# A change to a kernel

A Trainium2 kernel in raw Bass. Each change is traced through the code before it is run; then its result is given, and at the end why.

## The inputs

From the reference program:

~~~python
D_MODEL = 1024
BATCH = 1
SEQ = 1024
DEPTH = 1
GRID_W = 64
N_MIXERS = 3
HEAD_DIM = 64
D_FF = 4 * D_MODEL
D_PLE = 256
NA_HEADS = D_MODEL // HEAD_DIM
NA_KH_MAX = 8
NA_KW = 16
GQA_HEADS = D_MODEL // HEAD_DIM
GQA_KV_HEADS = GQA_HEADS // 4
GQA_GROUP = GQA_HEADS // GQA_KV_HEADS
Q_BLOCK = 128
ROPE_THETA = 10000.0
ML_HEADS = 8
ML_DV = D_MODEL // ML_HEADS
ML_DQK = ML_DV // 2
ML_CHUNK = 64
N_A = (DEPTH + N_MIXERS - 1) // N_MIXERS
N_B = (DEPTH + N_MIXERS - 2) // N_MIXERS
N_C = DEPTH // N_MIXERS
DN_ALPHA = (2 * DEPTH) ** 0.25
DN_BETA = (8 * DEPTH) ** -0.25
EPS = 1e-6
kernel_name = 'hybrid_natten_gqa_mlstm_encoder'
~~~

The reference program's inputs, by name, type and shape:

~~~text
x: float32 [1, 1024, 1024]
p: float32 [1, 1, 1024, 256]
na_w_qkv: float32 [1, 1024, 3072]
na_rpb: float32 [1, 16, 15, 31]
na_w_o: float32 [1, 1024, 1024]
gq_w_qkv: float32 [0, 1024, 1536]
gq_q_norm: float32 [0, 64]
gq_k_norm: float32 [0, 64]
gq_w_o: float32 [0, 1024, 1024]
ml_w_in: float32 [0, 1024, 3104]
ml_b_gates: float32 [0, 32]
ml_norm_g: float32 [0, 1024]
ml_w_o: float32 [0, 1024, 1024]
ln1_g: float32 [1, 1024]
ln1_b: float32 [1, 1024]
w_ff1: float32 [1, 1024, 4096]
w_ff2: float32 [1, 4096, 1024]
ln2_g: float32 [1, 1024]
ln2_b: float32 [1, 1024]
w_ple_gate: float32 [1, 1024, 1024]
w_ple_proj: float32 [1, 256, 1024]
~~~

## The kernel

This version passes the check below. Parts that the changes do not touch are left out, as marked.

~~~python
from contextlib import ExitStack
import numpy as np
import concourse.bass as bass
from concourse import mybir
P = 128
D = 1024
T = 1024
HEAD = 64
HEADS = D // HEAD
PAIRS = HEADS // 2
GRID_W = 64
ROWS = T // GRID_W
# ... lines 13 to 29 left out
K_, Q_ = range(2)
# ... lines 31 to 34 left out
TURN, LOW, WEIGH = 2, 3, 4
STEPS = PAIRS * UNITS + WEIGH + 1
# ... lines 37 to 42 left out
V_TILES = 2 * GROUPS
V_COUNTS = 4
# ... lines 45 to 47 left out
QUARTER = GROUPS // 2
# ... lines 49 to 64 left out
LN_LOAD_STEP = (11, 13)
# ... lines 66 to 83 left out
def pv_units_at(s):
    out = []
    for h in range(2):
        for k in range(GROUPS):
            if s == GROUPS * h + min(k + 1, GROUPS - 1) + WEIGH:
                out.append((h, k))
    return out
def out_low_at(j, s):
    steps = {(h, b): GROUPS * h + WEIGH + (8 if b else 5) for h in range(2) for b in range(2)}
    if j == PAIRS - 1:
        steps[1, 1] = GROUPS + WEIGH + 7
# ... lines 95 to 99 left out
def pieces_at(steps, g):
    return [(kind, jn, i) for jn in range(1, PAIRS) for kind in steps for i, step in enumerate(steps[kind])
# ... lines 102 to 107 left out
def aligned(at):
    return (at + 31) // 32 * 32
def build_program(nc, x, p, w_qkv, rpb, w_o, ln1_g, ln1_b, w_ff1, w_ff2, ln2_g, ln2_b, w_gate, w_proj, mask, out):
    with ExitStack() as ctx:
        S = Shared()
        S.raw_at = aligned(nc.sbuf_base)
        S.raw = ctx.enter_context(nc.sbuf_tensor("weight_raw", [P, 4, D], F32))
        S.ident = ctx.enter_context(nc.sbuf_tensor("identity", [P, P], F32))
        S.act_at = aligned(nc.sbuf_base)
        S.act = [ctx.enter_context(nc.sbuf_tensor(f"act_T_{n}", [P, KC, T], F32R)) for n in ("hi", "lo")]
        S.free_at = aligned(nc.sbuf_base)
        KB = 1024
        S.x1_tile = nc.alloc_sbuf_tensor_at("x1_tile", [P, 2, D], F32, offset=S.free_at + 96 * KB)
        S.gate_w = [[nc.alloc_sbuf_tensor_at(f"gate_w_{n}{i}", [P, D], F32R, offset=S.free_at + place * KB)
                     for i, place in enumerate(places)]
                    for n, places in (("hi", (80, 88, 64, 68)), ("lo", (84, 92, 76, 72)))]
        S.ps = [ctx.enter_context(nc.psum_tensor(f"bank{i}", [P, HALF], F32)) for i in range(8)]
        S.oT = nc.dram_tensor("attention_T", [PAIRS, P, T], F32).ap()
        S.v_parts = nc.dram_tensor("v_parts", [PAIRS, P, GROUPS, 2, 2, HEAD], F32)
        S.rpb_rows = nc.dram_tensor("rpb_rows", [GC, HEADS, DR, 3 * GC], F32).ap()
        S.k_first = nc.dram_tensor("first_k", [2, P, T], F32)
        S.q_first = nc.dram_tensor("first_q", [2, P, HALF], F32)
        S.rpb_stored = ctx.enter_context(nc.semaphore("rpb_rows_stored_and_mask_in"))
        S.raw_in, S.wo_in, S.ff_in = ([ctx.enter_context(nc.semaphore(f"{n}_raw_in{i}")) for i in range(4)]
                                      for n in ("qkv", "w_o", "mlp"))
        S.x1 = nc.dram_tensor("x_after_attention", [GROUPS, P, D], F32).ap()
        S.x1T = nc.dram_tensor("x1_transposed", [2, 2, P, KC // 2, HALF], F32).ap()
        S.gated = nc.dram_tensor("gate", [GROUPS, P, D], F32).ap()
        S.embedded = nc.dram_tensor("ple_embedding", [GROUPS, P, D], F32).ap()
        S.y0 = nc.dram_tensor("residual_and_ple", [GROUPS, P, D], F32).ap()
        S.hid = nc.dram_tensor("hidden_combinations", [len(PRODUCTS), UNITS1, P, HALF], F32).ap()
        S.out_stored = ctx.enter_context(nc.semaphore("out_stored"))
        S.embed_stored = [ctx.enter_context(nc.semaphore(f"embed_stored{i}")) for i in range(3)]
        S.wo_hi, S.wo_lo = (ctx.enter_context(nc.semaphore(f"{m}_then_w_o_{n}_done"))
                            for m, n in (("v_operand_sums", "hi"), ("v_block_summed", "lo")))
        S.x1_stored = [ctx.enter_context(nc.semaphore(f"x1_stored{i}")) for i in range(2)]
        S.x11 = nc.alloc_sbuf_tensor_at("x1_T_B11", [P, KC // 2, HALF], F32, offset=S.free_at + 56 * KB)[:, :, :]
        S.whole = [nc.alloc_sbuf_tensor_at(f"x1_T_whole{q}", [P, KC // 2, P], F32, offset=at)[:, :, :]
                   for q, at in enumerate((S.free_at + 120 * KB, S.free_at + 124 * KB - 128))]
        S.x1T_stored = ctx.enter_context(nc.semaphore("x1_T_stored"))
        S.y_full, S.y_free, S.x1_ready, S.x1_turned, S.x1_copied, S.x1_lo, S.gate_hi, S.gate_lo = (
            ctx.enter_context(nc.semaphore(n)) for n in ("y_full", "y_free", "x1_ready", "x1_turned", "x1_T_copied",
                                                         "x1_T_lo_done", "gate_w_hi_done", "gate_w_lo_done"))
        S.block = ctx.enter_context(nc.Block())
        with ExitStack() as first:
            S.w_at = aligned(nc.sbuf_base)
# ... lines 154 to 170 left out
def load_rows(sp, S, slot, a, row, rows=1, cols=D, column=0):
# ... lines 172 to 198 left out
            k = 4 * q + i
            mm = nc.tensor.transpose(x1_T_tile(S, t, q)[:, i * P:(i + 1) * P],
                                     S.x1_tile[:, t % 2, k * P:(k + 1) * P], S.ident[:, :])
        mm.then_inc(S.x1_turned, 1)
def x1_high(nc, act, S, t):
    for q in range(2):
        turned = x1_T_tile(S, t, q)[:, :].rearrange("p (i t) -> p i t", i=4)
        act.wait_ge(S.x1_turned, 2 * t + (q + 1))
        if x1_has_parts(t, q):
            nc.scalar.activation(S.act[0][:, 4 * q:4 * q + 4, t * P:(t + 1) * P], turned, ACT.Copy).then_inc(S.x1_copied, 1)
        if t:
            act.wait_ge(S.x1T_stored, 32 * t)
        nc.scalar.activation(S.whole[q], turned, ACT.Copy).then_inc(S.x1_copied, 1)
def x1_low(nc, dve, S, t):
    for q in range(2):
        if x1_has_parts(t, q):
            dve.wait_ge(S.x1_copied, x1_copies(t, q))
            nc.vector.tensor_tensor(S.act[1][:, 4 * q:4 * q + 4, t * P:(t + 1) * P],
                                    x1_T_tile(S, t, q)[:, :].rearrange("p (i t) -> p i t", i=4),
                                    S.act[0][:, 4 * q:4 * q + 4, t * P:(t + 1) * P].bitcast(F32),
                                    ALU.subtract).then_inc(S.x1_lo, 1)
def store_whole(sp, S, t):
    for q in range(2):
        sp.wait_ge(S.x1_copied, x1_copies(t, q))
        sp.dma_start(S.x1T[q, t // 4][:, :, t % 4 * P:(t % 4 + 1) * P], S.whole[q]).then_inc(S.x1T_stored, 16)
def store_x1(sp, S, t):
    sp.wait_ge(S.x1_ready, 2 * t + 2)
    sp.dma_start(S.x1[t], S.x1_tile[:, t % 2, :]).then_inc(S.x1_stored[t % 2], 16)
def broadcast_row(a):
    return bass.AP(a.tensor, a.offset, [[0, P], [1, D]])
def half_statistics(nc, row, stats, h, chain):
    nc.vector.bn_stats(stats[:, h, :], row[:, h * HALF:(h + 1) * HALF]).then_inc(chain, 1)
def layer_norm_start(nc, dve, stats, mv, chain, at):
    dve.wait_ge(chain, at + 2)
    nc.vector.memset(mv[:, 5:6], 0.0)
    nc.vector.bn_aggr(mv[:, 0:2], stats[:, :, :]).then_inc(chain, 1)
    dve.wait_ge(chain, at + 3)
    nc.vector.tensor_scalar_add(mv[:, 2:3], mv[:, 1:2], EPS).then_inc(chain, 1)
def layer_norm_finish(nc, dve, row, mv, gain, shift, chain, at, deviation, count, ready):
    tiled = row.rearrange("p (k t) -> p k t", t=P)
    nc.vector.scalar_tensor_tensor(out=tiled, in0=tiled, scalar=mv[:, 0:1], in1=gain, op0=ALU.subtract, op1=ALU.mult)\
        .then_inc(chain, 1)
    dve.wait_ge(deviation, count)
    nc.vector.reciprocal(mv[:, 4:5], mv[:, 3:4]).then_inc(chain, 1)
    dve.wait_ge(chain, at + 6)
    for h in range(2):
        cols = slice(h * HALF, (h + 1) * HALF)
        part = row[:, cols].rearrange("p (k t) -> p k t", t=P)
        nc.vector.scalar_tensor_tensor(out=part, in0=part, scalar=mv[:, 4:5], in1=shift[:, h * KC // 2:(h + 1) * KC // 2, :],
                                       op0=ALU.mult, op1=ALU.add).then_inc(ready, 1)
def attention(nc, S, x, w_qkv, rpb, mask, w_o, p, w_proj, ln_g, ln_b, w_gate):
    with ExitStack() as ctx:
        def sb(name, shape, dt=F32):
            return ctx.enter_context(nc.sbuf_tensor(name, shape, dt))
        def sem(name):
            return ctx.enter_context(nc.semaphore(name))
        pair_places = [aligned(nc.sbuf_base)]
        q_at = pair_places[0]
        q_st = sb("q_hi_lo", [P, 2, 2, T], F32R)
        k_st = []
        for n in ("hi", "lo"):
            pair_places.append(aligned(nc.sbuf_base))
            k_st.append(sb(f"k_{n}_twice", [P, 2, 2, T], F32R))
        second_at = [place + 2 * 4 * T for place in pair_places]
        embed_at = aligned(nc.sbuf_base)
        embed_out_tile = sb("embedding_place", [P, T])
        v_at = aligned(nc.sbuf_base)
        v_cat = sb("v_hi_lo", [P, 2, GROUPS, 2, 2, HEAD], F32R)
        bias_at = aligned(nc.sbuf_base)
        bias_in = sb("bias_in", [P, 2, ROWS, 3 * GC])
        inner_at = aligned(nc.sbuf_base)
        bias_inner = sb("bias_inner", [P, 2, NB])
        bias_full = sb("bias_full", [P, 2, NB])
        col_mask = sb("column_mask", [P, NB])
        score_at = aligned(nc.sbuf_base)
        score = sb("negated_scores", [P, 2, NB])
        nmax = sb("negated_max", [P, 4])
        total = sb("exp_total", [P, 4])
        recip = sb("total_reciprocal", [P, 4])
        spare = sb("spare", [P, 2])
# ... lines 279 to 284 stand in the diff
        proj_free = sem("proj_free")
        proj_hi = sem("proj_hi_done")
        bias_loaded = [sem(f"bias_loaded{h}") for h in range(2)]
        w_added = sem("w_v_added")
        bias_ready = sem("bias_ready")
        score_full = sem("score_full")
        score_done = sem("score_done")
        exp_done = sem("exp_done")
        recip_done = sem("x_sum_3_then_recip_done")
        prob_ready = sem("prob_ready")
        k_doubled = sem("k_doubled")
        v_full = sem("v_full")
        v_hi = sem("v_hi_done")
        v_lo = sem("v_lo_done")
        turned = sem("tile_turned")
        turned_hi = sem("tile_hi_done")
        turned_lo = sem("tile_lo_done")
        pv_done = sem("pv_done")
        low_done = sem("out_low_done")
        out_done = sem("out_done")
        out_stored, embed_stored = S.out_stored, S.embed_stored
        v_stored = ple_in = [sem(f"v_stored_then_ple_raw_in{i}") for i in range(V_COUNTS)]
        proj_w_hi = v_copied = sem("v_product_copied_then_w_proj_hi_done")
        proj_w_lo = s1_sum = sem("w_v_sum_1_then_w_proj_lo_done")
        p_turned = sem("p_turned")
        p_hi = x_raw = sem("x_raw_copied_then_p_hi_done")
        p_lo = t1_sum = sem("x_sum_1_then_p_lo_done")
        embed_full = sem("embed_full")
        embed_out = sem("embed_out")
        v_in = early_in = [sem(f"v_in_then_attention_early_in{t}") for t in range(2)]
        second_in = ln_in = sem("second_x_chunk_in_then_ln1_in")
        o_in = [sem(f"attention_tile_in{i}") for i in range(2)]
        tile_x_in = [sem(f"x_tile_in{i}") for i in range(2)]
        wo_hi, wo_lo = S.wo_hi, S.wo_lo
        v_operand_sum, v_sum = wo_hi, wo_lo
        early_hi = t_hi = sem("x_sum_hi_then_attention_early_hi_done")
        early_lo = t_lo = sem("x_sum_lo_then_attention_early_lo_done")
        o_hi = sem("attention_hi_done")
        o_lo = sem("attention_lo_done")
        y_full, y_free = S.y_full, S.y_free
        chain = sem("ln1_chain")
        deviation = sem("ln1_deviation")
        x1_ready, x1_stored = S.x1_ready, S.x1_stored
        chunk_in = [sem(f"chunk_in{k}") for k in range(4)]
        x_first_in, w_first_in = S.raw_in[3], S.raw_in[2]
        first_hi, first_lo = sem("first_w_v_hi_done"), sem("first_w_v_lo_done")
        first_step = sem("zeros_and_first_copy_done")
        ident_step = sem("identity_and_bias_place_step")
        x_turned = sem("x_turned")
        x_hi = sem("x_hi_done")
        x_lo = sem("x_lo_done")
        x3_sum = w_sums = recip_done
        block = S.block
        def at(name, shape, offset, dt=F32):
            return nc.alloc_sbuf_tensor_at(name, shape, dt, offset=offset)
        BLOCK = 4 * KC2 * HALF
        def raw_and_low(name, shape, offset):
# ... lines 342 to 350 stand in the diff
        x_sum_hi = [at(f"x_sum_hi{i}", [P, KC2, HALF], pair_places[1] + i * BLOCK, F32R) for i in range(2)]
        w_v_hi = [at(f"w_v_hi{i}", [P, KC2, HALF], place, F32R) for i, place in enumerate((q_at + BLOCK, S.w_at))]
        w11, w12, w_sum3, w_sum1 = (raw_and_low(f"w_v{n}", [P, KC2, HALF], place) for n, place in
                                    (("11", S.raw_at), ("12", S.raw_at + BLOCK), ("_sum3", S.w_at + BLOCK),
                                     ("_sum1", pair_places[2] + BLOCK)))
        w_sum2, w_sum4, w22 = w11, w12, w_sum1
        w11_lo = at("w_v11_low", [P, KC2, HALF], pair_places[1], F32R)
        w_kq = [raw_and_low(f"first_w_{n}", [P, KC, P], place) for n, place in (("k", S.w_at + BLOCK), ("q", prob_at))]
        w_kq_hi = [at(f"first_w_{n}_hi", [P, KC, P], place + BLOCK // 2, F32R)
                   for n, place in (("k", S.w_at + BLOCK), ("q", prob_at))]
        v_first = [at(f"v_product1_{i}", [P, HALF], place)[:, :] for i, place in
                   enumerate([inner_at + 4 * HALF * i for i in range(QUARTER - 1)] + [score_at])]
        v_five = at("v_product5", [P, QUARTER, HALF], prob_at + BLOCK)
        v_one_six = at("v_products1_6", [P, QUARTER, HALF], prob_at)
        x_part = {1: lambda part, k: S.act[part][:, k, 0:HALF], 2: lambda part, k: S.act[part][:, KC2 + k, 0:HALF],
                  3: lambda part, k: S.act[part][:, KC2 + k, HALF:T],
                  5: lambda part, k: (x_sum_hi[0], x_sum1[1])[part][:, k, :],
                  6: lambda part, k: x_sum42[1][:, k, HALF:T] if part else x_sum_hi[1][:, k, :],
                  7: lambda part, k: (x_sum_hi[0], x_sum3[1])[part][:, k, :],
                  4: lambda part, k: x_sum42[1][:, k, 0:HALF] if part else x_sum_hi[1][:, k, :]}
        x_sum_raw = {5: lambda k: x_sum1[0][:, k, :], 6: lambda k: x_sum42[0][:, k, HALF:T],
                     7: lambda k: x_sum3[0][:, k, :], 4: lambda k: x_sum42[0][:, k, 0:HALF]}
        w_raw = {1: w11[0], 2: w12[0], 5: w_sum1[0], 6: w_sum2[0], 7: w_sum3[0], 3: w_sum4[0], 4: w22[0]}
        w_low = {1: w11_lo, 2: w12[1], 5: w_sum1[1], 6: w_sum2[1], 7: w_sum3[1], 3: w_sum4[1], 4: w22[1]}
        def w_high(p):
            return w_v_hi[V_PRODUCTS.index(p) % 2]
        def v_done(p, i):
            return QUARTER * V_PRODUCTS.index(p) + i + 1
        def w_parts(p, k):
            return V_PARTS.index((p, k)) + 1
        def first_w_parts(kind, i):
            return V_PARTS.index((kind - 2, i)) + 1
        def x_sum_parts(p, k):
            return KC2 * V_SUMS.index(p) + k + 1
        def v_place_of(n):
            return v_place[n if n < 3 else (0, 3, 1, 2)[(n - 3) % 4]]
        def v_place_free(n):
            if n < 3:
                return v_stored[n], 16
            before = n - 3 if n == 3 else n - 4
            return v_stored[before % V_COUNTS], v_stores(before % V_COUNTS, before // V_COUNTS + 1)
        def v_stores(i, count=V_TILES // V_COUNTS):
            return 16 * (count + (i < len(AHEAD_GROUPS)))
        def v_tile_of(n):
            c, th = V_BLOCKS[n // QUARTER]
            return c, QUARTER * th + n % QUARTER
        KB = 1024
        wo_places = [pair_places[0], pair_places[1], pair_places[2], v_at, second_at[0], second_at[1]]
        wo_late = [at(f"w_o_{n + 2}", [P, 2, D], place, F32R) for n, place in enumerate(wo_places)]
        o_raw = at("attention_tile", [P, 2, KC, P], second_at[2])
        xin = at("x_tile", [P, 2, D], S.free_at + 112 * KB)
        o_part = [at(f"attention_tile_{n}", [P, 2, KC, P], place, F32R)
                  for n, place in (("hi", S.raw_at), ("lo", S.free_at + 104 * KB))]
        x1 = S.x1_tile
        stats, mv = sb("ln1_stats", [P, 2, 2, 6]), sb("ln1_mean_var", [P, 2, 8])
        act_raw = [at(f"act_places_{i}", [P, KC, T], S.act_at + 32 * KB * i) for i in range(2)]
        def wo(part, n):
            return S.w[part][:, n, :, :].rearrange("p k n -> p (k n)") if n < 2 else wo_late[n - 2][:, part, :]
        def early_raw(t):
            return act_raw[t][:, :, HALF:HALF + P]
        gain, shift = (act_raw[i][:, :, T - P:T] for i in range(2))
        def early_part(part, t):
            return S.act[part][:, :, HALF + (t + 1) * P:HALF + (t + 2) * P]
        TILES = [(t, t % 2, t // 2) for t in range(GROUPS)]
        def proj_part(part, k, half):
            return S.act[part][:, 2 * k + half, 0:HALF]
        def p_bank(n):
            return proj_ps[n == 3]
        WARM = (4, 4)
        TAIL = 2
        def low_count(kind, jn, pieces=W_LOWS):
            return W_LOWS * (2 * jn + kind - 1) + pieces
        def high_count(kind, jn, pieces=W_HIGHS):
            return W_HIGHS * (2 * jn + kind - 1) + pieces
        def chunk_there(k):
            return chunk_in[k % 4], 16 if k < 2 else 32 if k < 4 else 48 if k < 6 else 64
        W_SUM_1, W_SUM_2, W_SUM_3, W_SUM_4, W_22 = (w_added, 32), (w_added, 48), (w_added, 80), (w_added, 112), (chunk_in[1], 64)
        V_LOADED = 16 * (PAIRS // 2)
        def v_first_bank(i):
            return S.ps[4 + i][:, :]
# ... lines 431 to 436 left out
        def v_there(n):
            i = n % QUARTER
            return ((v_full, v_done(2, i)), (v_sum, QUARTER + i + 1), (v_sum, 2 * QUARTER + i + 1),
                    (v_full, v_done(4, i)))[n // QUARTER]
# ... lines 441 to 452 left out
        def x_raw_dest(k, t):
            place = x_sum42[0][:, k - KC2, :] if k >= KC2 else x_sum3[0][:, k, :]
            return place.rearrange("p (g r c) -> p r g c", r=ROWS, c=GC)[:, t * 8:t * 8 + 8, :, :]
# ... lines 456 to 473 left out
        def p_turns_at(s):
            return [n for n, at_step in enumerate(P_TURN_STEP) if at_step == s]
# ... lines 476 to 480 left out
        def _(sp):
# ... lines 482 to 505 left out
            def load_w_block(place, row, c):
                return sp.dma_start(place[:, :, :], w_block(row, c))
# ... lines 508 to 511 left out
            def store_v(n):
                c, g = v_tile_of(n)
                row = 2 * 2 * HEAD
                sp.wait_ge(v_lo, n + 1)
                dst = bass.AP(S.v_parts, (c * (PAIRS // 2) * P * GROUPS + g) * row,
                              [[GROUPS * row, P], [P * GROUPS * row, PAIRS // 2], [1, row]])
                sp.dma_start(dst, v_place_of(n)[:, :, :, :].bitcast(F32)
                             .rearrange("p (j h) a d -> p j (h a d)", h=2)).then_inc(v_stored[n % V_COUNTS], 16)
            def load_v(par, jn):
                row = GROUPS * 2 * 2 * HEAD
                sp.dma_start(v_cat[:, par, :, :, :, :].bitcast(F32).rearrange("p g h a d -> p (g h a d)"),
                             bass.AP(S.v_parts, jn * P * row, [[row, P], [1, row]])).then_inc(v_in[par], 16)
            for k in range(KC):
                if k >= 4:
                    sp.wait_ge(*chunk_there(k - 4))
                    sp.wait_ge(x_turned, x_turns(k - 4, 1))
                if k == 1:
                    sp.wait_ge(chunk_in[0], 16)
                if k == 0:
                    sp.dma_start(*x_chunk(k, 0)).then_inc(chunk_in[k], 16)
                    sp.dma_start(*x_chunk(k, 1)).then_inc(x_first_in, 16)
                else:
                    sp.dma_start(*x_chunk(k, None)).then_inc(second_in if k == 1 else chunk_in[k % 4], 16)
                load_w_v(k).then_inc(chunk_in[k % 4] if k else w_first_in, 16)
                if k == 1:
                    load_first_w(K_, 0, KC2).then_inc(S.raw_in[0], 16)
                if k == KC2:
                    load_first_w(K_, KC2, KC2).then_inc(S.raw_in[1], 16)
                if k == KC2 + 1:
                    load_w_block(w_sum1[0], 0, 1).then_inc(s1_sum, 16)
            sp.wait_ge(S.raw_in[1], 16)
            sp.wait_ge(x_turned, x_turns(KC2, 1))
            load_first_w(Q_, 0, KC).then_inc(S.raw_in[1], 16)
            sp.sem_inc(out_stored, 16)
            for c in range(GC):
                src = bass.AP(rpb.tensor, rpb.offset + KW - 1 - GC - c, [[DC, HEADS * DR], [1, 3 * GC]])
                sp.dma_start(S.rpb_rows[c].rearrange("h r w -> (h r) w"), src).then_inc(S.rpb_stored, 16)
            sp.dma_start(col_mask[:, :], mask).then_inc(S.rpb_stored, 16)
            sp.wait_ge(v_full, v_done(2, QUARTER - 1))
            load_w_block(w_sum4[0], 1, 0).then_inc(w_first_in, 16)
            sp.wait_ge(proj_full, 2)
            sp.wait_ge(chunk_in[0], 48)
            load_w_block(w_sum3[0], 0, 0).then_inc(chunk_in[0], 16)
            def store_first(e):
                kind, t, _ = AHEAD_GROUPS[e]
                sp.wait_ge(proj_free, 4 + 2 * (e + 1))
                place, width = (S.q_first, HALF) if kind == Q_ else (S.k_first, T)
                sp.dma_start(bass.AP(place, t * HALF, [[width, P], [P * width, 2], [1, HALF]]),
                             kq_place[e][:, :, :].bitcast(F32)).then_inc(v_stored[e], 16)
            def load_first():
                sp.wait_ge(v_full, v_done(7, QUARTER - 1))
                for e in range(len(AHEAD_GROUPS)):
                    sp.wait_ge(v_stored[e], 16)
                for part in range(2):
                    for rows in (slice(0, HEAD), slice(HEAD, P)):
                        sp.dma_start(k_st[part][rows, 0, :, :].bitcast(F32),
                                     bass.AP(S.k_first, part * P * T, [[T, HEAD], [HEAD * T, 2], [1, T]]))\
                          .then_inc(k_doubled, 16)
                for h in range(2):
                    for part in range(2):
                        rows = slice(HEAD * ((h + part) % 2), HEAD * ((h + part) % 2 + 1))
                        sp.dma_start(q_st[rows, 0, h, 0:HALF].bitcast(F32),
                                     bass.AP(S.q_first, (part * P + h * HEAD) * HALF, [[HALF, HEAD], [1, HALF]]))\
                          .then_inc(k_doubled, 16)
            for e in range(len(AHEAD_GROUPS)):
                store_first(e)
            for n in range(QUARTER):
                store_v(n)
            sp.wait_ge(v_full, v_done(5, QUARTER - 1))
            sp.wait_ge(chunk_in[1], 48)
            load_w_block(w22[0], 1, 1).then_inc(chunk_in[1], 16)
            sp.wait_ge(ident_step, 3)
            sp.wait_ge(S.rpb_stored, 16 * (GC + 1))
            sp.sem_inc(bias_ready, 2)
            for h in range(2):
                load_bias(h, 0)
            load_first()
            for n in range(QUARTER, 2 * QUARTER):
                store_v(n)
            sp.wait_ge(v_full, v_done(3, QUARTER - 1))
            load_w(Q_, 0)
            load_w(K_, P)
            for n in range(2 * QUARTER, 3 * QUARTER):
# ... lines 595 to 605 stand in the diff
                sp.wait_ge(w_hi, high_count(kind, jn - 1))
                sp.wait_ge(w_lo, low_count(kind, jn - 1))
                load_w(kind, jn * P)
            def load_p(th):
                for i in range(4):
                    sp.dma_start(S.raw[:, 2 + th, i * PLE:(i + 1) * PLE], token_tile(p, 4 * th + i)).then_inc(ple_in[2 + th], 16)
            def store_out(j):
                sp.wait_ge(out_done, 4 * j + (4 + 2))
                sp.dma_start(bass.AP(S.oT.tensor, j * P * T, [[T, P], [1, T]]), o_st[:, :]).then_inc(out_stored, 16)
            for j in range(LAST):
                if j + 2 < PAIRS:
                    next_w(K_, j + 2)
                if j == LAST - 1:
                    load_p(1)
                    for k in range(PC):
                        if k:
                            sp.wait_ge(w_lo, low_count(K_, LAST))
                        load_rows(sp, S, k, w_proj, k * P).then_inc(ple_in[k], 16)
                if j:
                    load_bias(1, j + 1)
                    store_out(j - 1)
                sp.wait_ge(pv_done, UNITS * j + 3)
                load_v(1 - j % 2, j + 1)
                if j + 2 < PAIRS:
                    next_w(Q_, j + 2)
                if j == LAST - 1:
                    sp.wait_ge(w_lo, low_count(Q_, LAST))
                    load_p(0)
                k_twice(1 - j % 2, j + 1)
                if j + 2 < PAIRS:
                    load_bias(0, j + 2)
            def load_wo(n):
                load_rows(sp, S, n % 4, w_o, n * P).then_inc(S.wo_in[n % 4], 16)
            for n in range(PC):
                sp.wait_ge(proj_w_lo, W_SUMS_1 + n + 1)
                load_wo(n)
            sp.wait_ge(p_turned, 2)
            load_wo(2)
            for u in range(2 * GROUPS):
                t, half = divmod(u, 2)
                if u in LN_LOAD_STEP:
                    place, a = ((gain, ln_g), (shift, ln_b))[LN_LOAD_STEP.index(u)]
                    sp.wait_ge(proj_full, PAIR_GROUPS * PAIRS)
                    src = bass.AP(a.tensor, a.offset, [[0, P], [P, KC], [1, P]])
                    sp.dma_start(place, src).then_inc(ln_in, 16)
                if u in EARLY_LOAD_STEP:
                    i = EARLY_LOAD_STEP.index(u)
                    sp.wait_ge(out_stored, 16 * PAIRS)
                    sp.dma_start(early_raw(i)[:, 0:LAST, :], bass.AP(S.oT.tensor, i * P, [[T, P], [P * T, LAST], [1, P]]))\
                      .then_inc(early_in[i], 16)
                if u in WO_LOAD_STEP:
                    n = WO_LOAD_STEP[u]
                    sp.wait_ge(wo_lo, V_TOTALS + n - 3)
                    load_wo(n)
                if u == OUT_STORE_STEP:
                    store_out(LAST - 1)
                if u == THIRD_WO_STEP:
                    sp.wait_ge(p_turned, 4)
                    load_wo(3)
                sp.wait_ge(embed_out, u + 1)
                sp.dma_start(S.embedded[t, :, half * HALF:(half + 1) * HALF], embed_place(u)).then_inc(embed_stored[u % 3], 16)
            sp.wait_ge(score_full, UNITS * PAIRS)
            for i in range(2):
                sp.dma_start(o_raw[:, i, 0:LAST, :],
                             bass.AP(S.oT.tensor, (2 + i) * P, [[T, P], [P * T, LAST], [1, P]])).then_inc(o_in[i], 16)
            sp.wait_ge(out_done, 4 * LAST + (4 + 2))
            for i in range(2):
                sp.dma_start(o_raw[:, i, LAST, :], o_st[:, (2 + i) * P:(3 + i) * P]).then_inc(o_in[i], 16)
            store_out(LAST)
            def load_attention(t, par):
                sp.wait_ge(o_lo, t + 1)
                sp.dma_start(o_raw[:, par, :, :], bass.AP(S.oT.tensor, t * P, [[T, P], [P * T, KC], [1, P]]))\
                  .then_inc(o_in[par], 16)
            def load_x(t, par):
                sp.wait_ge(y_free, 2 * t + 2)
                sp.dma_start(xin[:, par, :], token_tile(x, t)).then_inc(tile_x_in[par], 16)
            def store(t, par):
                store_x1(sp, S, t)
            for i in range(2):
                sp.sem_inc(x1_stored[i], 16)
# ... lines 686 to 717 left out
        def _(pool):
# ... lines 719 to 747 left out
            def add_w_block(place, row, c, nth):
                if nth:
                    pool.wait_ge(w_added, 16 * nth)
                nc.gpsimd.dma_start(place[:, :, :], w_block(row, c), accum_op=ALU.add).then_inc(w_added, 16)
# ... lines 752 to 826 left out
        def _(act):
# ... lines 828 to 841 left out
            def w_v_high(p, k):
# ... lines 843 to 847 left out
                if V_PRODUCTS.index(p) >= 2:
                    act.wait_ge(v_full, v_done(V_PRODUCTS[V_PRODUCTS.index(p) - 2], QUARTER - 1))
                nc.scalar.activation(w_high(p)[:, k, :], w_raw[p][:, k, :], ACT.Copy, scale=-1.0 if p == 3 else 1.0)\
                    .then_inc(first_hi, 1)
            def x_sum_high(p, k):
                if p == 5:
                    act.wait_ge(t1_sum, x_turns(k, 1))
                    act.wait_ge(v_full, v_done(1, QUARTER - 1))
                elif p == 6:
                    act.wait_ge(v_operand_sum, 2 * k + 1)
                elif p == 7:
                    act.wait_ge(x3_sum, 2 * k + 2)
                    act.wait_ge(v_full, v_done(5, QUARTER - 1))
                else:
                    act.wait_ge(v_operand_sum, 2 * k + 2)
                    act.wait_ge(v_full, v_done(6, QUARTER - 1))
# ... lines 864 to 880 left out
            def v_copy(p, i):
                if p == 6:
                    act.wait_ge(v_sum, i + 1)
                else:
                    act.wait_ge(v_full, v_done(p, i))
# ... lines 886 to 917 left out
            def proj_work(s):
                if s in PROJ_STEP:
                    k = PROJ_STEP.index(s)
                    act.wait_ge(proj_full, PAIR_GROUPS * PAIRS - 1)
                    act.wait_ge(ple_in[k], v_stores(k) + 16)
# ... lines 923 to 927 left out
            def embedded(u):
                act.wait_ge(embed_full, u + 1)
                if u == 2:
                    act.wait_ge(bias_ready, 2 * PAIRS + 2)
                if u >= 3:
                    act.wait_ge(embed_stored[u % 3], 16 * (u // 3))
                nc.scalar.activation(embed_place(u), embed_bank(u)[:, :], ACT.Copy).then_inc(embed_out, 1)
            def last_pair_work(s):
                if s in EARLY_SPLIT_STEP:
                    t = EARLY_SPLIT_STEP.index(s)
                    act.wait_ge(early_in[t], V_LOADED + 16)
                    nc.scalar.activation(early_part(0, t)[:, 0:LAST, :], early_raw(t)[:, 0:LAST, :], ACT.Copy)\
                        .then_inc(early_hi, 1)
                if s == LAST_SPLIT_STEP:
                    act.wait_ge(out_done, 4 * LAST + (3 + 2))
                    for t in range(2):
                        nc.scalar.activation(early_part(0, t)[:, LAST, :], o_st[:, t * P:(t + 1) * P], ACT.Copy)\
                            .then_inc(o_hi, 1)
            act.sem_inc(exp_done, 2)
            x_high(0, 0)
            x_raw_copy(0, 0)
            w_v_high(1, 0)
            x_raw_copy(0, 1)
            for k in range(1, KC):
                x_high(k, 0)
                if k != KC2:
                    x_raw_copy(k, 0)
                if k == 1:
                    w_v_high(1, 1)
                x_high(k, 1)
                if k == KC2:
                    x_raw_copy(k, 0)
                x_raw_copy(k, 1)
                if k == 1:
                    first_w_high(K_, 0)
                if k == KC2:
                    first_w_high(K_, 1)
                if k < KC - 1:
                    w_v_high(1 + (k + 1) // KC2, (k + 1) % KC2)
                if k == KC2 - 1:
                    for i in range(QUARTER):
                        v_copy(1, i)
                if k > KC2:
                    x_sum_high(5, k - KC2 - 1)
            for i in range(W_HIGHS):
                first_w_high(Q_, i)
            x_sum_high(5, KC2 - 1)
            w_v_high(5, 0)
            first_evac(0)
            w_v_high(5, 1)
            first_evac(1)
            for k in range(2, KC2):
                w_v_high(5, k)
            first_evac(2)
            for k in range(KC2):
                w_v_high(6, k)
                x_sum_high(6, k)
                v_high(k)
            for i in range(QUARTER):
                v_copy(5, i)
            for k in range(KC2):
                w_v_high(7, k)
                x_sum_high(7, k)
            for i in range(QUARTER):
                v_copy(6, i)
            for k in range(KC2):
                w_v_high(3, k)
            for k in range(KC2):
                x_sum_high(4, k)
            for k in range(KC2):
                w_v_high(4, k)
            for n in range(QUARTER, 2 * QUARTER + 2):
                v_high(n)
            for i in range(W_HIGHS):
                split(Q_, 0, i)
            for n in range(2 * QUARTER + 2, V_TILES):
                v_high(n)
            for g in range(-UNITS, 0):
                for piece in pieces_at(HIGH_STEP, g):
                    split(*piece)
# ... lines 1008 to 1014 stand in the diff
                    embedded(u)
                if g < PAIRS * UNITS:
                    softmax_exp(j, s)
                if 0 <= g - TURN < PAIRS * UNITS:
                    turned_tile(*divmod(g - TURN, UNITS))
                for jo, so in pairs_at(g):
                    for h, b in out_low_at(jo, so):
                        out_low(jo, h, b)
                for which in evacs_at(g):
                    evac(*which)
                for piece in pieces_at(HIGH_STEP, g):
                    split(*piece)
                proj_work(last)
                last_pair_work(last)
            def split(t, par, nth):
                act.wait_ge(o_in[par], 16 * (nth + 1))
                act.wait_ge(y_full, 2 * t + 2)
                nc.scalar.activation(o_part[0][:, par, :, :], o_raw[:, par, :, :], ACT.Copy).then_inc(o_hi, 1)
            def tile(t, par, nth):
                if t < GROUPS - 2:
                    split(t + 2, par, nth + 1)
                if t in GATE_SPLIT_TILE:
                    i = GATE_SPLIT_TILE.index(t)
                    if i == 0:
                        for n in range(3):
                            act.wait_ge(S.embed_stored[n], 16 * len(range(n, 2 * GROUPS, 3)))
                    gate_high(nc, act, S, i)
                if t == GROUPS - 1:
                    x1_high(nc, act, S, t - 1)
                    act.wait_ge(y_full, 2 * t + (2 + 4))
                    gate_high(nc, act, S, 3)
                act.wait_ge(chain, LN_STEPS * t + 4)
                nc.scalar.activation(mv[:, par, 3:4], mv[:, par, 2:3], ACT.Sqrt).then_inc(deviation, 1)
                if 0 < t < GROUPS - 1:
                    x1_high(nc, act, S, t - 1)
            for each in TILES:
                tile(*each)
        @block.vector
        def _(dve):
            def evac(jn, gi, h):
                par, kind, cols = jn % 2, gi // 2, slice(gi % 2 * HALF, (gi % 2 + 1) * HALF)
                own, other = slice(HEAD * h, HEAD * (h + 1)), slice(HEAD * (1 - h), HEAD * (2 - h))
                src = proj_ps[gi % 2][own, :]
                dve.wait_ge(proj_hi, 2 * PAIR_GROUPS * jn + (2 * gi + h + 1))
                if kind == Q_:
                    low = nc.vector.scalar_tensor_tensor(out=q_st[other, par, h, cols], in0=src, scalar=Q_SCALE,
                                                         in1=q_st[own, par, h, cols].bitcast(F32), op0=ALU.mult,
                                                         op1=ALU.subtract)
                else:
                    low = nc.vector.tensor_tensor(k_st[1][own, par, h, cols], src, k_st[0][own, par, h, cols].bitcast(F32),
                                                  ALU.subtract)
                low.then_inc(proj_free, 1)
            def w_v_low(p, k):
                dve.wait_ge(first_hi, w_parts(p, k))
                if p == 3:
                    low = nc.vector.scalar_tensor_tensor(out=w_low[p][:, k, :], in0=w_raw[p][:, k, :], scalar=-1.0,
                                                         in1=w_high(p)[:, k, :].bitcast(F32), op0=ALU.mult, op1=ALU.subtract)
                else:
                    low = nc.vector.tensor_tensor(w_low[p][:, k, :], w_raw[p][:, k, :], w_high(p)[:, k, :].bitcast(F32),
                                                  ALU.subtract)
                low.then_inc(first_lo, 1)
            def x_sum_low(p, k):
                dve.wait_ge(t_hi, x_sum_parts(p, k))
                if p == 5:
                    dve.wait_ge(v_operand_sum, 2 * k + 1)
                elif p == 6:
                    dve.wait_ge(v_operand_sum, 2 * k + 2)
                nc.vector.tensor_tensor(x_part[p](1, k), x_sum_raw[p](k), x_part[p](0, k).bitcast(F32),
                                        ALU.subtract).then_inc(t_lo, 1)
            def x_sum_first(k, t):
                nc.vector.tensor_tensor(x_sum1_dest(k, t), x_raw_dest(k, t), x_chunk_T(k, t)[:, :, 0:QUARTER, :],
                                        ALU.subtract).then_inc(t1_sum, 1)
            def x_sum_third(k, t):
                dve.wait_ge(x_raw, x_turns(k - KC2, t))
                dest = x_sum3[0][:, k - KC2, :].rearrange("p (g r c) -> p r g c", r=ROWS, c=GC)[:, t * 8:t * 8 + 8, :, :]
                nc.vector.tensor_tensor(dest, dest, x_chunk_T(k, t)[:, :, QUARTER:GROUPS, :], ALU.subtract).then_inc(x3_sum, 1)
            def first_w_low(kind, i):
                part = slice(i * KC2, (i + 1) * KC2)
                dve.wait_ge(first_hi, first_w_parts(kind, i))
                nc.vector.tensor_tensor(w_kq[kind][1][:, part, :], w_kq[kind][0][:, part, :],
# ... lines 1095 to 1105 left out
            def v_total(p, i):
                dve.wait_ge(v_full, v_done(p, i))
# ... lines 1108 to 1283 left out
        def _(pe):
# ... lines 1285 to 1320 left out
            def v_products(p, i, k, passes=(0, 1, 2)):
# ... lines 1322 to 1327 left out
                if k == KC2 - 1 and (1 in passes if p in (1, 2) else True):
                    mm.then_inc(v_full, 1)
# ... lines 1330 to 1344 left out
            def first_project(e, k):
# ... lines 1346 to 1349 left out
                for n, (wp, ap) in enumerate(PASSES):
# ... lines 1351 to 1421 left out
            def turn_p_rows(n):
                c, th = n % 2, n // 2
                pe.wait_ge(ple_in[2 + th], v_stores(2 + th) + 64)
# ... lines 1425 to 1434 left out
            def embed(u):
# ... lines 1436 to 1445 left out
                for k in range(PC):
                    for n, (wp, ap) in enumerate(PASSES):
# ... lines 1448 to 1451 left out
            def out_products(t, par, k, h, tile):
                for n, (wp, ap) in enumerate(PASSES):
# ... lines 1454 to 1498 left out
            for g in range(STEPS):
# ... lines 1500 to 1503 left out
                if 0 <= g - TURN < PAIRS * UNITS:
                    turn_p(*divmod(g - TURN, UNITS))
# ... lines 1506 to 1546 left out
PREP = (1, 5, 6, 2, 7, 4, 3)
# ... lines 1548 to 1552 left out
FIRST_STEP = {p: CUBES * i for i, p in enumerate(PRODUCTS)}
# ... lines 1554 to 1563 left out
def mlp(nc, S, w_ff1, w_ff2, ln_g, ln_b, w_gate, out):
    with ExitStack() as ctx:
# ... lines 1566 to 1605 left out
        x12, x22, x21 = (at(f"x1_T_{n}", [P, KH4, HALF], free + place * KB)
                         for n, place in (("B12", 32), ("B22", 40), ("B21", 48)))
# ... lines 1608 to 1679 left out
        def w1_part(part, u, p):
            place = (7 * u + PREP.index(p)) % W1_PLACES
            if place < 4:
                return S.act[part][:, 0:KH4, HALF + P * place:HALF + P * (place + 1)]
            return columns(wb_slot(part, place - 4))
# ... lines 1685 to 1756 left out
        def _(sp):
# ... lines 1758 to 1765 left out
            def load_block(place, half, cols, count):
                src = bass.AP(w_gate.tensor, w_gate.offset + half * KH4 * P * D + cols * HALF, [[D, P], [P * D, KH4], [1, HALF]])
                sp.dma_start(place, src).then_inc(count, 16)
# ... lines 1769 to 1901 left out
            for i, t in enumerate(OUT_ORDER[:-1]):
                sp.wait_ge(out_ready, i + 1)
                sp.dma_start(token_tile(out, t), y[:, t, :]).then_inc(out_stored, 16)
            for i, cols in enumerate(STORE_COLUMNS):
# ... lines 1906 to 2142 left out
        def _(dve):
# ... lines 2144 to 2513 left out
            for i, cols in enumerate(LAST_COLUMNS):
# ... lines 2515 to 2532 left out
        def _(pe):
            def gate_product(n, t):
# ... lines 2535 to 2557 left out
                for k in range(KH4):
                    if n < 2 and t == 0 and k % 2 == 0:
                        pe.wait_ge(S.gate_lo, 2 * n + k // 2 + 1)
                    for i, (wp, ap) in enumerate(PASSES):
# ... lines 2562 to 2579 left out
            def unit_product(u, p):
# ... lines 2581 to 2611 left out
                for k in range(KH4):
                    for n, (wp, ap) in enumerate(PASSES):
# ... lines 2614 to 2638 left out
            def product(bank, n, t, weights, start, stop, p):
                for k in range(KH4):
                    for i, (wp, ap) in enumerate(PASSES):
# ... lines 2642 to 2654 left out
            for t in range(PAIR_TILES):
                n = LAST_FROM + t
                free_bank(4, t)
                for b in range(CUBES):
# ... lines 2659 to 2663 left out
                    for i, cols in enumerate(LAST_COLUMNS):
# ... lines 2665 to 2686 left out
~~~

## The check

Each version is built for the chip and then run in the instruction-level simulator with its race detector on. The run must end, and the outputs must be finite and agree with the reference within bounds. A version can fail by a data race, a semaphore race, a deadlock, NaN or inf, wrong values, a read of memory that it has not written, or a refusal by the build. The simulator fills memory that was never written with NaN and refuses most reads of bytes that still belong to an earlier tile.

## Change 1, to the kernel above

~~~diff
--- before.py
+++ after.py
@@ -279,6 +279,7 @@
         prob_at = aligned(nc.sbuf_base)
         prob = sb("probabilities", [P, 4, NB])
         pT = [sb(f"prob_T_{n}", [P, 4, NB], F32R) for n in ("hi", "lo")]
+        o_low_at = aligned(nc.sbuf_base)
         o_low = sb("out_low_part", [P, 2, HALF])
         o_st = sb("out_T", [P, T])
         proj_full = sem("proj_full")
@@ -342,9 +343,9 @@
             return at(name, shape, offset), at(f"{name}_lo", shape, offset, F32R)
         x_places = [at(f"x_chunk{k}", [P, D], prob_at + 4 * D * k)[:, :] for k in range(4)]
         v_place = [at(f"v_tile_parts{i}", [P, HALF // HEAD, 2, HEAD], place, F32R)
-                   for i, place in enumerate((prob_at + 2 * BLOCK, prob_at + 2 * BLOCK + 4 * D, embed_at, S.raw_at))]
+                   for i, place in enumerate((o_low_at, o_low_at + 4 * D, embed_at, S.raw_at))]
         kq_place = [at(f"first_k_q_parts{e}", [P, 2, HALF], place, F32R)
-                    for e, place in enumerate((prob_at + 2 * BLOCK, prob_at + 2 * BLOCK + 4 * D, embed_at))]
+                    for e, place in enumerate((o_low_at, o_low_at + 4 * D, embed_at))]
         x_sum1 = raw_and_low("x_sum1", [P, KC2, HALF], q_at)
         x_sum3 = raw_and_low("x_sum3", [P, KC2, HALF], pair_places[2])
         x_sum42 = raw_and_low("x_sum42", [P, KC2, T], v_at)
@@ -595,11 +596,14 @@
                 store_v(n)
             sp.wait_ge(w_lo, low_count(Q_, 0))
             load_w(Q_, P)
+            for i in range(V_COUNTS):
+                sp.wait_ge(v_stored[i], v_stores(i, 3))
+            sp.wait_ge(v_full, v_done(4, QUARTER - 1))
+            load_v(0, 0)
             for n in range(3 * QUARTER, V_TILES):
                 store_v(n)
             for i in range(V_COUNTS):
                 sp.wait_ge(v_stored[i], v_stores(i))
-            load_v(0, 0)
             for h in range(2):
                 load_bias(h, 1)
             def next_w(kind, jn):
@@ -1008,7 +1012,7 @@
             for g in range(STEPS):
                 j, s = divmod(g, UNITS)
                 last = g - UNITS * LAST
-                if g == TURN:
+                if g == 2 * WEIGH:
                     for i in range(V_COUNTS):
                         act.wait_ge(v_stored[i], v_stores(i))
                 for u in embeds_at(last - 1):
~~~

### Trace

1. Hunks in order.
 - A new name `o_low_at` takes the address before `o_low`.
 - `v_place` 0 and 1 and `kq_place` 0 and 1 move from `prob_at + 2 * BLOCK` and `+ 4 * D` to `o_low_at` and `+ 4 * D`.
 - On sync, `load_v(0, 0)` moves ahead of the last four `store_v`, behind waits on `v_stored[i]` at `v_stores(i, 3)` and on `v_full`.
 - On scalar, the wait for all `v_stored` moves from `g == TURN` (2) to `g == 2 * WEIGH` (8).

2. Sizes. A `v_place` tile is [P, 8, 2, 64], 1024 words, 4096 bytes; a `kq_place` tile is [P, 2, 512], also 4096. `o_low` is [P, 2, 512], 4096 bytes, and `o_st` is [P, 1024], 4096. So place 0 lies on `o_low` and place 1 on `o_st`, if they are adjacent, which multiples of 32 bytes give. No space is added, and the F32R views keep their shapes.

3. Can an early tile collide with the new places? The printed neighbours are `x_places` (prob_at to +16384), `v_five` (+8192 to +16384), `v_one_six` (the first 8192) and the first q weights (within the first 8192). The old places began at +16384, inside `pT`; the new ones begin after the whole of `pT`. No printed startup tile reaches them. `kq_place` before `v_place` is still ordered by `v_place_free(n)`: `v_stored[n], 16` for n < 3, and the rotation (0, 3, 1, 2) is unchanged.

4. Who first writes `o_low` and `o_st` for their own use? `out_low_at` gives `GROUPS * h + WEIGH + 5`, so for j=0, h=0, b=0 the step is 9, then 12, then 17 and 20. The scalar wait at g=8 stands at the head of its iteration, ahead of step 9, and requires 16 * (4 + 1) = 80 on counts 0 to 2 and 64 on count 3: every store has finished reading. The vector write of `o_st` is left out; the names `low_done` and `out_done` suggest it follows `out_low`, but its wait is not visible.

5. What did the g=2 wait also protect? `turned_tile` starts writing `pT` at g=2. The stored tiles no longer lie there. Could `v_five`, under the first `pT` tile, still be read by vector? The chain to a turned tile goes exp, vector reciprocal, Pool probability work, `prob_ready`, PE turn, scalar copy. The vector V work belongs to the earlier phase of that FIFO engine, and PE finishes product 4 before attention. The exact vector lines are left out; nothing printed leaves a late reader.

6. Sync waits by number. QUARTER is 4 and V_TILES 16. After n = 0..11 each count has three tile stores; counts 0 to 2 also have one store of the first groups. `v_stores(i, 3)` is 64, 64, 64, 48, exactly the maximum then issued, as the fourth store comes later on the same queue. Each wait therefore means complete DMAs; the Trainium skill says only the full increment shows that data landed. Later `load_p` and `w_proj` increments of these semaphores come in iteration j = LAST - 1, behind `pv_done` of earlier pairs, well after scalar g=8.

7. Does pair 0 depend on tiles 12 to 15? `load_v(0, 0)` reads `v_parts[0]`, all eight groups, both heads: column half c=0 in both token halves. `V_BLOCKS` is left out, but `v_there` ties block 0 to product 2 and block 3 to product 4. Product 4 uses an x sum with `w22`, loaded by `load_w_block(w22[0], 1, 1)`: column half 1. Product 3 uses x's second half with `w_sum4`, a sum only first loaded from block (1, 0), so column half 0 for block 2, which waits on product 3, is only likely. So c=0 is likely blocks 0 and 2, n = 0..3 and 8..11, all covered. Block 3 writes at `c * (PAIRS // 2)`, pairs 4 to 7, disjoint from the read in DRAM.

8. Destination. `v_cat` par 0 covers 8192 bytes at `v_at`, the k=0,1 rows of `x_sum42`. Raw and low share that place. Product 4 reads `x_sum42[1][:, k, 0:HALF]` on PE. `sp.wait_ge(v_full, v_done(4, QUARTER - 1))` is 28 of 28, fired by the last matmul, and matmuls complete in order. Scalar's and vector's raw reads precede those matmuls through the sum counts. Product 6 is earlier.

9. Deadlock? Tiles 12 to 15 need places freed by stores up to n=11, already issued. Product 4's `w22` load is earlier on sync. Scalar g=8 needs stores 12 to 15, which follow sync waits that need nothing from attention. The final `v_stored` waits remain before `load_bias(h, 1)` and the pair loop, so `load_v(1, 1)` and pairs 4 to 7 stay covered.

10. Weighing: no fault follows from the printed lines. The riskiest access is the early load over `x_sum42`, closed by the `v_full` wait; the DRAM side rests on product 4 being column half 1. The unseen vector write of `o_st` leaves some doubt. A pass is forecast.

Verdict before the run: it passes the check (chance of passing: 83 in 100).

### Result

The version passed the check.

## Why change 1 passed

A near version failed with a data race:

~~~text
RaceCondition: Single-core race (core 0)
WRITE(v_hi_lo) without proper synchronization with prior op READ(x_sum42_lo_78) which is PE instruction #434, but this WRITE is only synchronized with PE instructions through #432. The current op is SDMA packets on HWDGE queue of SP (qSPDynamicHW) engines 0,1,2,3,4,5,6,7,8,9,10,11,12,13,14,15 (#91 on engine 0).
Prior Instruction I-5222 :  PE Matmult out=[dt.float32@bank4_set:[[512, 128], [1, 512]]] in=[dt.float32r@w_v_hi0_81_set:[[2048, 128], [1, 512]], dt.float32r@x_sum42_lo_78_set:[[4096, 128], [1, 128]]] start_tensor_calc=False stop_tensor_calc=False tile_size=(128, 128) tile_position=(0, 0) 
[cut]
~~~

From that version to this one:

~~~diff
--- before.py
+++ after.py
@@ -599,4 +599,5 @@
             for i in range(V_COUNTS):
                 sp.wait_ge(v_stored[i], v_stores(i, 3))
+            sp.wait_ge(v_full, v_done(4, QUARTER - 1))
             load_v(0, 0)
             for n in range(3 * QUARTER, V_TILES):
~~~

The early `load_v(0, 0)` could most easily have broken on the bytes it writes. `v_cat` starts at `v_at`, and `x_sum42 = raw_and_low("x_sum42", [P, KC2, T], v_at)` lies there too. Product 4 reads `x_sum42[1][:, k, 0:HALF]` as a PE operand. The line that keeps this right is `sp.wait_ge(v_full, v_done(4, QUARTER - 1))`.

The near version lacks exactly that line. Its message names the pair: the write of `v_hi_lo` by SP's DMA against the read of `x_sum42_lo_78` by PE instruction #434, with the write synchronized only through #432. The store waits before it cover tiles up to n = 11 only, and the kernel before the change kept `load_v(0, 0)` behind the stores of tiles 12 to 15, whose parts come from product 4 by `v_there`.

The rule comes from the message: a DMA write needs a semaphore path from every earlier reader of those bytes on another engine. The TensorEngine page adds that matmuls start and complete in program order, so the last increment of product 4 covers its earlier reads.

In DRAM, `v_stores(i, 3)` gives 64, 64, 64, 48, all the increments issued so far, so tiles 0 to 11 have landed. Tiles 12 to 15 appear to go to pairs 4 to 7, which this load does not read; `V_BLOCKS` is not printed.

On a chip. No chip run of this version is shown, and a pass in the simulator leaves that open.

The trace in hindsight. The forecast was right. Step 8 decided it: it named the overlap of `v_cat` with `x_sum42` and the closing wait, which the near version's message confirms. Recounted: `v_done(4, 3)` is 4 * 6 + 3 + 1 = 28 if product 4 is seventh. `V_PRODUCTS` is left out, but scalar's printed `w_v_high` calls run 1, 2, 5, 6, 7, 3, 4, and the message's `w_v_hi0` needs an even index in `w_high`, which rules out sixth (24), so the "28 of 28" of step 8 stands. The store counts 64, 64, 64, 48 hold. Steps 4 and 5 rested on left-out vector lines, and step 7 inferred `V_BLOCKS`. Step 7 also says that block 2 waits on product 3, but the printed `v_there` makes it wait on `v_sum`, whose tie to product 3 is in left-out lines; the pass settles for the simulator that `o_st` is not written too early and that pair 0 needs no tile of the last four.

To carry over. When a DMA load is moved ahead of stores whose waits covered it, list every reader and writer of the tile that shares its destination bytes, and check that the remaining waits cover each of them, apart from the waits for the DRAM source.
